# A change to a kernel

A Trainium2 kernel in raw Bass. Each change is traced through the code before it is run; then its result is given, and at the end why.

## The inputs

From the reference program:

~~~python
D_MODEL = 1024
BATCH = 1
SEQ = 256
DEPTH = 1
HEAD_DIM = 64
MOBA_HEADS = 8
MOBA_WIDTH = MOBA_HEADS * HEAD_DIM
MOBA_BLOCK = 256
MOBA_TOPK = 3
MOBA_Q_CHUNK = 16
DIFF_HEADS = 4
DIFF_QK_DIM = HEAD_DIM
DIFF_V_DIM = 2 * HEAD_DIM
DIFF_WIDTH = DIFF_HEADS * DIFF_V_DIM
MIX_WIDTH = MOBA_WIDTH + DIFF_WIDTH
IN_SPLITS = (MOBA_WIDTH, MOBA_WIDTH, MOBA_WIDTH,
             DIFF_HEADS * 2 * DIFF_QK_DIM, DIFF_HEADS * 2 * DIFF_QK_DIM, DIFF_WIDTH)
IN_COLS = sum(IN_SPLITS)
ATTN_Q_BLOCK = 128
ROPE_THETA = 10000.0
EPS = 1e-6
NEG_INF = -1e30
PEER_HEADS = 8
PEER_NKEYS = 128
PEER_EXPERTS = PEER_NKEYS * PEER_NKEYS
PEER_DK = 256
PEER_HALF = PEER_DK // 2
PEER_TOPK = 16
PEER_TOK_CHUNK = 128
MEM_LEN = 256
N_BRANCH = 3
MIX_W = D_MODEL // 2
CONV_K = 3
SB_HEADS = 8
SB_HEAD_DIM = MIX_W // SB_HEADS
SB_BLOCK = 128
RET_HEADS = 4
RET_HEAD_DIM = MIX_W // RET_HEADS
RET_CHUNK = 128
XA_HEADS = 4
XA_HEAD_DIM = D_MODEL // XA_HEADS
D_FF = 4 * D_MODEL
ROPE_BASE = 10000.0
def setup_inputs(seed=0):
    out = dict(first_inputs(seed))
    for name, value in second_inputs(seed + 1).items():
        if name != "x":
            out[name + "_2"] = value
    return out
def setup_inputs(seed=0):
    import zlib
    import numpy as np
    out = dict(_drawn_inputs(seed))
    spreads = {}
    factors = {'attn_norm': 3.49,
     'q_norm_moba': 6.968,
     'k_norm_moba': 8.0,
     'q_norm_diff': 8.0,
     'k_norm_diff': 8.0,
     'lambda_k1': 183.936,
     'lambda_q2': 7.039,
     'lambda_k2': 8.0,
     'moba_out_gain': 7.491,
     'diff_out_gain': 8.0,
     'ffn_norm': 8.0,
     'norm_mix_g_2': 3.257,
     'b_gate_2': 8.0,
     'conv_b_2': 7.764,
     'ret_norm_g_2': 8.0,
     'norm_xa_g_2': 8.0,
     'norm_mem_g_2': 8.0,
     'norm_mlp_g_2': 16.607,
     'final_g_2': 21.632,
     'lambda_q1': 64.0}
    for name, (base, spread) in spreads.items():
        noise = np.random.default_rng([zlib.crc32(name.encode()), seed]).standard_normal(out[name].shape)
        drawn = base * np.exp(spread * noise) if base else spread * noise
        out[name] = __import__('jax').numpy.asarray(drawn.astype(out[name].dtype))
    for name, factor in factors.items():
        out[name] = (out[name] * factor).astype(out[name].dtype)
    return out
~~~

## The kernel

This version passes the check below. Parts that the changes do not touch are left out, as marked.

~~~python
from contextlib import ExitStack
import numpy as np
import concourse.bass as bass
from concourse import mybir
F32 = mybir.dt.float32
F32R = mybir.dt.float32r
U32 = mybir.dt.uint32
ALU = mybir.AluOpType
ACT = mybir.ActivationFunctionType
AX = mybir.AxisListType.X
P = 128
D = 1024
KT = D // P
T = 256
TT = T // P
EPS = 1e-6
NEG = -1e30
LAMBDA_INIT = 0.2
RING = 4
# ... lines 20 to 29 stand in the diff
N_CHUNKS = 0
for _name, _n in STREAM:
    FIRST[_name] = N_CHUNKS
# ... lines 33 to 49 left out
for _name, _n in [("cos", 256), ("sin", 256), ("decay", 4 * SC), ("mask", SC), ("tri", 128), ("ones", 128)]:
    C3[_name] = (_c, _n)
# ... lines 52 to 64 stand in the diff
        for g in range(4):
            add((name, "hT", g))
# ... lines 67 to 71 left out
    def transposed(name, n, first):
        for c in range(n):
            add((name, c), first + 2 * c + 1)
# ... lines 75 to 78 left out
        for half in range(2):
            add(("qkT", g, half))
    for step in range(12 + 4):
# ... lines 82 to 91 left out
    for keys, _, _ in memory_work(16):
        for key, chunk in keys:
            add(key, chunk)
    for g in range(4):
# ... lines 96 to 111 stand in the diff
    for w in range(2):
# ... lines 113 to 148 left out
    norm("mlp")
    transposed("mlp_up", 16, FIRST["mlp_up"])
# ... lines 151 to 157 stand in the diff
DVE_CHUNKS = [FIRST["w_in"] + 4 * g + 7 for g in range(4)]
# ... lines 159 to 170 left out
def split_order():
    keys = []
    for name in ("attn", "mem", "mixT", "ffn", "mix", "reT", "sbT", "xa", "xo_h", "mlp"):
        if name in NORMS:
            keys += [(name, "hT", g) for g in range(4)]
# ... lines 176 to 182 stand in the diff
        def S(name):
            if name not in sems:
                sems[name] = ctx.enter_context(nc.semaphore(name))
            return sems[name]
        start = -(-nc.sbuf_base // 32) * 32
        place = [0]
        def tensor_at(name, shape, dtype, off):
            return nc.alloc_sbuf_tensor_at(name, [P] + shape, dtype, offset=start + 4 * off)
        def tensor(name, shape, dtype=F32):
            off = place[0]
            place[0] += -(-int(np.prod(shape)) // 8) * 8
            assert start + 4 * place[0] <= nc.sbuf_usable_end
            return tensor_at(name, shape, dtype, off)
        ring = tensor("ring", [RING, CHUNK])
        w_hi = tensor("w_hi", [RING, CHUNK], F32R)
        w_lo = tensor("w_lo", [RING, CHUNK], F32R)
        hT_at = place[0]
        hT_hi = tensor("hT_hi", [KT, T], F32R)
        hT_lo = tensor("hT_lo", [KT, T], F32R)
# ... lines 202 to 211 stand in the diff
        hid_hl = tensor_at("hidden_hl", [2, 32, T], F32R, arena_at + 16384)
# ... lines 213 to 225 stand in the diff
        used = [0]
        def stats(n):
            used[0] += n
            assert used[0] <= 512
            return stat[:, used[0] - n:used[0]]
        def tiles(ap, t=TT):
            return ap.rearrange("p (t n) -> p t n", t=t)
        ident = con("ident")
# ... lines 234 to 237 left out
        hT = [(hT_hi[:, k, :], hT_lo[:, k, :]) for k in range(KT)]
        xn = tiles(A(0, 2048))
# ... lines 240 to 253 left out
        hd_rs = [stats(16) for _ in range(4)]
        nmax, psums, prec = stats(32), stats(32), stats(32)
# ... lines 256 to 282 stand in the diff
        nat2 = [rq, rk, sv, rv, rg]
# ... lines 284 to 307 left out
        def open_bank(pe, key):
            n = at[key][0]
            if n >= 8:
                pe.wait_ge(bank_evacuated[n % 8], n // 8)
            return banks[n % 8]
        def take(eng, key):
            n, chunk, results, _ = at[key]
            if chunk is None:
                eng.wait_ge(result_done, results)
            else:
                eng.wait_ge(chunk_done, chunk + 1)
            return banks[n % 8]
        def evac_sem(key):
            return bank_evacuated[at[key][0] % 8]
# ... lines 322 to 327 stand in the diff
            def mark(self, ins):
                ins.then_inc(self.sem, 1)
                self.n += 1
            def sync(self):
                if self.n:
                    self.eng.wait_ge(self.sem, self.n)
            def link(self, ins):
                self.mark(ins)
                self.sync()
        split_at = split_order()
        def nat_keys(name):
            if name == "y":
                return [(("y", t, half), t, slice(512 * half, 512 * half + 512))
                        for t in range(TT) for half in range(2)]
            return [((name, n, t), t, slice(512 * n, 512 * n + 512)) for n in range(2) for t in range(TT)]
# ... lines 343 to 363 left out
        def _(pe):
            def weight(c, cols):
                return w_hi[:, c % RING, cols], w_lo[:, c % RING, cols]
            def wait_weight(c):
                pe.wait_ge(S("lo_made"), c + 1)
            def product(out_, stationary, moving, start, stop):
                pe.matmul(out_, stationary[0], moving[0], start=start, stop=False)
                pe.matmul(out_, stationary[0], moving[1], start=False, stop=False)
                return pe.matmul(out_, stationary[1], moving[0], start=False, stop=stop)
# ... lines 373 to 396 left out
            def transposed_into(out_, c, ready=None):
                for k in range(KT):
                    if ready and k % 2 == 0:
                        ready(k // 2)
                    mm = product(out_, weight(c, slice(k * P, (k + 1) * P)), h_(k), k == 0, k == KT - 1)
                mm.then_inc(chunk_done, 1)
            def transposed(name, pair, ready=None):
                bank = open_bank(pe, (name, pair))
                for j in range(2):
                    c = FIRST[name] + 2 * pair + j
                    wait_weight(c)
                    transposed_into(bank[:, j * T:(j + 1) * T], c, ready if j == 0 else None)
            def turn(key, parts):
                bank = open_bank(pe, key)
                for i, part in enumerate(parts):
                    mm = pe.transpose(bank[:, i * P:(i + 1) * P], part, ident)
                mm.then_inc(result_done, 1)
# ... lines 414 to 424 left out
            def normed(name):
                return lambda g: wait_evacuated(pe, (name, "hT", g))
# ... lines 427 to 486 left out
            for g in range(4):
                turn(("mixT", g), [att[:, t, k * P:(k + 1) * P] for k in (2 * g, 2 * g + 1) for t in range(TT)])
            for n in range(2):
# ... lines 490 to 566 stand in the diff
            for c in range(4):
                transposed("in_sqk", c)
            for w in range(2):
                pe.wait_ge(S("ret_roped"), w + 1)
                src = tiles((rqr, rkr)[w])
# ... lines 572 to 576 left out
            def score_T(key, kT_, qT_):
                bank = open_bank(pe, key)
                pe.matmul(bank[:, 0:T], kT_[:, 0:P], qT_, start=True, stop=True)
                pe.matmul(bank[:, T:SC], kT_[:, P:T], qT_[:, P:T], start=True, stop=True)\
                  .then_inc(result_done, 1)
# ... lines 582 to 682 left out
        def _(act):
            own = Own(act, "act_own")
            made = [0]
            def hi_parts(last):
                while made[0] <= min(last, N_CHUNKS - 1):
                    c = made[0]
                    act.wait_ge(slot_loaded[c % RING], 16 * (c // RING + 1))
                    if c >= RING:
                        act.wait_ge(chunk_done, c - RING + 1)
                    nc.scalar.activation(w_hi[:, c % RING, :], ring[:, c % RING, :], ACT.Copy)\
                      .then_inc(S("hi_made"), 1)
                    made[0] += 1
            def hi_before(key):
                last = at[key][3]
                hi_parts(last + RING - 1 if last >= 0 else 1)
            def copy_out(key, dst, scale=1.0, n=512, last=True, src=None):
                hi_before(key)
                bank = take(act, key)
                ins = nc.scalar.activation(dst, bank[:, 0:n] if src is None else src(bank), ACT.Copy, scale=scale)
                if last:
                    ins.then_inc(evac_sem(key), 1)
            def split_hi(key, dsts, gains=None):
                hi_before(key)
                bank = take(act, key)
                for i, dst in enumerate(dsts):
# ... lines 708 to 714 stand in the diff
                            act.wait_ge(S(f"x_loaded{t}"), 16)
                        nc.scalar.activation(junk[:, t, :], src[:, t, :], ACT.Square,
                                             accum_out=ss[name][:, 0, t:t + 1]).then_inc(S("sumsq"), 1)
                    return
# ... lines 719 to 724 stand in the diff
                            wait_evacuated(act, key)
                    cols = slice(512 * n, 512 * n + 512)
                    nc.scalar.activation(junk[:, t, cols], src[:, t, cols], ACT.Square,
                                         accum_out=ss[name][:, n, t:t + 1]).then_inc(S("sumsq"), 1)
# ... lines 729 to 732 left out
            act.dma_start(c1[:, :], c1_in).then_inc(S("c1_loaded"), 16)
# ... lines 734 to 737 left out
            nc.scalar.activation(lam[:, 2:4], lam[:, 0:2], ACT.Exp).then_inc(S("lam_exp"), 1)
            for n in range(6):
                for t in range(TT):
                    hi_before(("w_in", n, t))
                    bank = take(act, ("w_in", n, t))
                    if n < 4:
                        nc.scalar.activation(sq1[n][:, t * 512:(t + 1) * 512], bank[:, :], ACT.Square)\
                          .then_inc(S("squares"), 1)
# ... lines 746 to 779 left out
            nc.scalar.activation(xn, att, ACT.Square).then_inc(S("att_squares"), 1)
            memory_out(16)
            act.wait_ge(S("head_gain"), 1)
            for g in range(4):
                ks = (2 * g, 2 * g + 1)
                split_hi(("mixT", g), [hT[k] for k in ks], [ghead[:, k:k + 1] for k in ks])
            sumsq("ffn", xs, xn)
# ... lines 787 to 846 stand in the diff
# ... lines 847 to 854 left out
            for q in range(2):
# ... lines 856 to 859 left out
                nc.scalar.activation(e, e, ACT.Ln, bias=1.0).then_inc(S("log_ready"), 1)
# ... lines 861 to 905 left out
                ins.then_inc(evac_sem(("xs", h)), 1)
# ... lines 907 to 925 left out
        def _(pool):
# ... lines 927 to 948 left out
            def lo_part(slot, c):
                pool.wait_ge(S("hi_made"), c + 1)
                nc.gpsimd.tensor_tensor(w_lo[:, slot, :], ring[:, slot, :], w_hi[:, slot, :].bitcast(F32),
                                        ALU.subtract).then_inc(S("lo_made"), 1)
            def lo_parts(last):
                last = min(last, N_CHUNKS - 1)
                while made[0] <= last:
# ... lines 956 to 961 left out
                    elif made[0] in DVE_CHUNKS:
                        pool.wait_ge(S("lo_by_dve"), DVE_CHUNKS.index(made[0]) + 1)
                        nc.gpsimd.memset(lo_mark, 0.0).then_inc(S("lo_made"), 1)
                        made[0] += 1
                    else:
# ... lines 967 to 973 stand in the diff
# ... lines 974 to 978 left out
# ... lines 979 to 1007 stand in the diff
            for name in ("xa", "mlp", "final"):
                norm(name)
        @block.vector
        def _(dve):
            own = Own(dve, "dve_own")
            v = nc.vector
            def split_lo(key, dsts, gains=None):
                bank = take(dve, key)
                dve.wait_ge(S("split_hi"), split_at[key])
                for i, dst in enumerate(dsts):
                    b = bank[:, i * T:(i + 1) * T]
                    if gains is None:
                        ins = v.tensor_tensor(dst[1], b, dst[0].bitcast(F32), ALU.subtract)
                    else:
                        ins = v.scalar_tensor_tensor(dst[1], b, gains[i], dst[0].bitcast(F32), ALU.mult, ALU.subtract)
                ins.then_inc(evac_sem(key), 1)
            def scaled(name, t, src, dst):
                dve.wait_ge(S("rstd"), 2 * seq[name] + t + 1)
                v.tensor_scalar(dst[:, t, :], src[:, t, :], rstd[name][:, t:t + 1], None, ALU.mult)\
                 .then_inc(S("xn_ready"), 1)
# ... lines 1028 to 1031 left out
            def norm(name, src, dst, gcol):
                for t in range(TT):
                    scaled(name, t, src, dst)
                norm_low(name, gcol)
            def add(key, t, cols):
                v.tensor_tensor(xs[:, t, cols], xs[:, t, cols], take(dve, key)[:, :], ALU.add)\
                 .then_inc(evac_sem(key), 1)
# ... lines 1039 to 1107 left out
            for step in range(12 + 2):
# ... lines 1109 to 1135 left out
                if step >= 2:
# ... lines 1137 to 1145 left out
                    ins.then_inc(evac_sem(("pv", u)), 1)
# ... lines 1147 to 1161 left out
            for g in range(4):
                ks = (2 * g, 2 * g + 1)
# ... lines 1164 to 1169 stand in the diff
                own.sync()
# ... lines 1171 to 1262 stand in the diff
            sin = o_c3["sin"].rearrange("p (t n) -> p t n", t=TT)
# ... lines 1264 to 1394 left out
                v.scalar_tensor_tensor(y_out[:, t, :], xs[:, t, :], rstd["final"][:, t:t + 1], fgain,
                                       ALU.mult, ALU.mult).then_inc(S("y_ready"), 1)
# ... lines 1397 to 1403 left out
    cols = CHUNK * P // k
    w = w.reshape(k // P, P, n // cols, cols)
    return w.transpose(2, 1, 0, 3).reshape(-1, P, CHUNK)
def rows(vec):
    return np.broadcast_to(np.asarray(vec).reshape(1, -1), (P, np.asarray(vec).size))
# ... lines 1409 to 1420 left out
    diag = np.where(i[None, :] <= i[:, None], f(0), f(NEG))
# ... lines 1422 to 1433 left out
def kernel(**inputs):
# ... lines 1435 to 1438 left out
    w_in, w_in_2 = a["w_in"][0], a["w_in_2"][0]
    h = 512
# ... lines 1441 to 1454 stand in the diff
        "in_gate": transposed_chunks(w_in_2[:, 10 * h:]),
# ... lines 1456 to 1468 left out
        np.eye(P, dtype=f), rows(np.arange(P, dtype=f)), columns(a["attn_norm"]), columns(a["ffn_norm"]),
# ... lines 1470 to 1478 left out
    arrays = {
# ... lines 1480 to 1485 stand in the diff
    nc = bacc.Bacc("TRN2", target_bir_lowering=False, num_devices=1)
# ... lines 1487 to 1492 left out
~~~

## The check

Each version is built for the chip and then run in the instruction-level simulator with its race detector on. The run must end, and the outputs must be finite and agree with the reference within bounds. A version can fail by a data race, a semaphore race, a deadlock, NaN or inf, wrong values, a read of memory that it has not written, or a refusal by the build. The simulator fills memory that was never written with NaN and refuses most reads of bytes that still belong to an earlier tile.

## Change 1, to the kernel above

~~~diff
--- before.py
+++ after.py
@@ -20,10 +20,15 @@
 CHUNK = 1024
 SC = 384
 PEER_H, PEER_K, NKEY = 8, 16, 128
-EXPERT_CHUNKS = NKEY
-EXPS_AT = 80
-EARLY_CHUNKS = 96
-STREAM = [("w_in", 24), ("xk", 8), ("xv", 8), ("w_out", 8), ("query", 16), ("down", EXPERT_CHUNKS), ("up", EXPERT_CHUNKS),
+EXPERTS = NKEY * NKEY
+UNITS = TT * PEER_H
+SLOTS = UNITS * PEER_K
+BATCH = 4
+GATHERS = 13
+DIAGS = 8
+FIRST_LO = 10
+FIRST_GATHERS = 8
+STREAM = [("w_in", 24), ("xk", 8), ("xv", 8), ("w_out", 8), ("query", 16),
           ("in_nat", 20), ("in_sqk", 8), ("in_conv", 12), ("in_gate", 24), ("branch", 12), ("w_o", 8),
           ("xq", 8), ("xo", 8), ("mlp_up", 32), ("mlp_down", 32)]
 FIRST = {}
@@ -52,13 +57,13 @@
     _c += _n
 N_C3 = _c
 LAST = {_name: FIRST[_name] + _n - 1 for _name, _n in STREAM}
-BEFORE = {"ffn": "w_out", "mix": "up", "xa": "w_o", "mlp": "xo", "final": "mlp_down"}
+BEFORE = {"ffn": "w_out", "mix": "query", "xa": "w_o", "mlp": "xo", "final": "mlp_down"}
 HALVES = {"mix": [(0, 0), (1, 0), (0, 1), (1, 1)]}
 for _name in ("ffn", "xa", "mlp", "final"):
     HALVES[_name] = [(0, 0), (0, 1), (1, 0), (1, 1)]
 NORMS = ["attn", "mem", "ffn", "mix", "xa", "mlp", "final"]
 def plan():
-    order, passed = [], {}
+    order = []
     def add(key, chunk=None):
         order.append((key, chunk))
     def norm(name):
@@ -96,16 +101,14 @@
         add(("mixT", g))
     natural("w_out", 2, 4, FIRST["w_out"])
     norm("ffn")
-    transposed("query", 8, FIRST["query"])
-    for t in range(TT):
-        for q in range(4):
-            add(("sub", t, q))
-    passed[len(order)] = FIRST["down"] + EARLY_CHUNKS - 1
-    for g in range(2):
-        add(("slotT", g))
+    for h in range(PEER_H + 1):
+        if h < PEER_H:
+            add(("query", h), FIRST["query"] + 2 * h + 1)
+        if h > 0:
+            add(("sub", h - 1))
     for t in range(TT):
         for half in range(2):
-            add(("y", t, half), LAST["up"] if t else None)
+            add(("y", t, half))
     norm("mix")
     natural("in_nat", 5, 4, FIRST["in_nat"])
     transposed("in_sqk", 4, FIRST["in_sqk"])
@@ -151,7 +154,7 @@
     natural("mlp_down", 2, 16, FIRST["mlp_down"])
     table, results, last = {}, 0, -1
     for n, (key, chunk) in enumerate(order):
-        last = chunk if chunk is not None else passed.get(n, last)
+        last = chunk if chunk is not None else last
         results += chunk is None
         table[key] = (n, chunk, results, last)
     return table
@@ -176,7 +179,7 @@
         else:
             keys += [(name, g) for g in range(2 if name in ("reT", "sbT") else 4)]
     return {key: i + 1 for i, key in enumerate(keys)}
-def build(nc, x_in, mem_in, stream, sub_keys, c1_in, c2_in, c3_in, fg_in, out):
+def build(nc, x_in, mem_in, stream, sub_keys, experts, ffn_rows, c1_in, c2_in, c3_in, fg_in, out):
     at = plan()
     with ExitStack() as ctx:
         sems = {}
@@ -202,10 +205,10 @@
         xs = tensor("x_res", [TT, D])
         c1 = tensor("c1", [N_C1])
         stat = tensor("stat", [512])
-        slotT_mem = tensor("slotT", [4 * (T + 8)])
+        diag_mem = tensor("diag", [DIAGS * P])
         arena_at = place[0]
         arena = tensor("arena", [32768])
-        onehots_mem = tensor_at("onehot_rows", [2 * KT * T], F32, hT_at)
+        late_rows = tensor_at("late_rows", [2 * KT * T], F32, hT_at)
         conv_hl = tensor_at("conv_hl", [2, 4, T], F32R, arena_at + 23424)
         sb_hl = tensor_at("stick_hl", [2, 4, T], F32R, arena_at + 21376)
         re_hl = tensor_at("ret_hl", [2, 4, T], F32R, arena_at + 14848)
@@ -213,13 +216,9 @@
         banks = [ctx.enter_context(nc.psum_tensor(f"bank{b}", [P, 512], F32)) for b in range(8)]
         slot_loaded = [S(f"slot_loaded{s}") for s in range(RING)]
         bank_evacuated = [S(f"bank_evacuated{b}") for b in range(8)]
-        tile_banks = banks[RING:2 * RING]
-        assert all(at[("slotT", g)][0] % 8 < RING for g in range(2))
         chunk_done, result_done = S("chunk_done"), S("result_done")
         def A(off, n):
             return arena[:, off:off + n]
-        def Wk(off, n):
-            return A(EARLY_CHUNKS * T + off, n)
         def con(name):
             o, n = C1[name]
             return c1[:, o:o + n]
@@ -256,27 +255,31 @@
         lam = stats(8)
         o_ss, o_rs = stats(24), stats(24)
         ghead = stats(8)
-        scores = Wk(0, 4096).rearrange("p (t j n) -> p t j n", t=TT, j=16)
-        top_s = Wk(4096, 512).rearrange("p (t j n) -> p t j n", t=TT, j=16)
-        top_u = Wk(4608, 512).bitcast(U32).rearrange("p (t j n) -> p t j n", t=TT, j=16)
-        top_f = Wk(5120, 512).rearrange("p (t j n) -> p t j n", t=TT, j=16)
-        slotT = slotT_mem[:, :].rearrange("p (w t) -> p w t", w=4)
-        cand = Wk(0, 2048).rearrange("p (h n) -> p h n", h=8)
-        best_s = Wk(2048, 256).rearrange("p (t h n) -> p t h n", t=TT, h=8)
-        pos_u = Wk(2304, 256).bitcast(U32).rearrange("p (t n) -> p t n", t=TT)
-        half_u = Wk(2560, 512).bitcast(U32).rearrange("p (w t n) -> p w t n", w=2, t=TT)
-        half_f = Wk(3072, 512).rearrange("p (w t n) -> p w t n", w=2, t=TT)
-        slots = Wk(3584, 512)
-        slot_i = slots.rearrange("p (w t n) -> p w t n", w=2, t=TT)
-        gates = Wk(2304, 256).rearrange("p (t n) -> p t n", t=TT)
-        gsum = stats(32)
-        tok_slots = stats(4).rearrange("p (b w) -> p b w", b=2)
-        onehotA = onehots_mem[:, 0:1024].rearrange("p (b t n) -> p b t n", b=2, t=4)
-        onehotB = onehots_mem[:, 1024:2048].rearrange("p (b t n) -> p b t n", b=2, t=4)
-        sq_rows = onehots_mem[:, 2048:3072].rearrange("p (b n) -> p b n", b=4)
-        queryT = A(4096, 4096).rearrange("p (j t) -> p j t", j=16)
+        gain_rows = A(2048, 1024)
+        dot_junk = [A(2048, 1024), A(3072, 1024)]
+        queryT = A(4096, 4096).rearrange("p (h w t) -> p h w t", h=8, w=2)
         subk = A(8192, 2048).rearrange("p (j n) -> p j n", j=16)
-        S_by_tok = arena[:, :].rearrange("p (j t) -> p j t", t=T)
+        scores = A(10240, 4096).rearrange("p (h t w n) -> p h t w n", h=8, t=TT, w=2)
+        top_s = A(14336, 32).rearrange("p (w n) -> p w n", w=2)
+        top_u = A(14368, 32).bitcast(U32).rearrange("p (w n) -> p w n", w=2)
+        top_f = A(14400, 32).rearrange("p (w n) -> p w n", w=2)
+        pos_u = A(14432, 16).bitcast(U32)
+        half_u = A(14464, 32).bitcast(U32).rearrange("p (w n) -> p w n", w=2)
+        half_f = A(14496, 32).rearrange("p (w n) -> p w n", w=2)
+        slot_i = A(14528, 32).rearrange("p (w n) -> p w n", w=2)
+        w_slot = A(14560, 16)
+        gelus = A(14576, 16)
+        cand = A(14592, 256)
+        same = A(14848, 512)
+        best_s = A(15360, 256).rearrange("p (u n) -> p u n", u=UNITS)
+        expert_u = A(15616, 256).bitcast(U32)
+        gates = A(15872, 256)
+        dots = A(16128, 256)
+        neg_best, gsum, grec = stats(UNITS), stats(UNITS), stats(UNITS)
+        diag = diag_mem[:, :].rearrange("p (b n) -> p b n", b=DIAGS)
+        rows_buf = [A(16384 + 2048 * i, 2048) for i in range(8)] + [A(4096 + 2048 * i, 2048) for i in range(3)] \
+            + [late_rows[:, 2048 * i:2048 * i + 2048] for i in range(2)]
+        assert len(rows_buf) == GATHERS
         z2 = A(0, 8 * SC).rearrange("p (h n) -> p h n", h=8)
         ebuf = A(3072, 8 * SC).rearrange("p (h n) -> p h n", h=8)
         sv, rq, rk, rv, rg = (tiles(A(6144 + 1024 * i, 1024)) for i in (2, 0, 1, 3, 4))
@@ -322,6 +325,12 @@
         def wait_evacuated(eng, key):
             n = at[key][0]
             eng.wait_ge(bank_evacuated[n % 8], n // 8 + 1)
+        def used_by(eng, slot):
+            n_tile = PEER_H * PEER_K
+            if slot % n_tile == n_tile - 1:
+                eng.wait_ge(result_done, at[("y", slot // n_tile, 1)][2])
+            else:
+                eng.wait_ge(S("slot_used"), slot - slot // n_tile + 1)
         class Own:
             def __init__(self, eng, name):
                 self.eng, self.sem, self.n = eng, S(name), 0
@@ -490,77 +499,35 @@
                 natural("w_out", 4, n, h_, FIRST["w_out"],
                         (lambda g: wait_evacuated(pe, ("mixT", g))) if n == 0 else None)
             norm("ffn", xn)
-            for c in range(8):
-                transposed("query", c, normed("ffn") if c == 0 else None)
             pe.wait_ge(S("subk_loaded"), 16)
-            for c in range(8):
-                wait_evacuated(pe, ("query", c))
+            def sub_scores(h):
+                wait_evacuated(pe, ("query", h))
+                bank = open_bank(pe, ("sub", h))
+                for t in range(TT):
+                    for w in range(2):
+                        i = 2 * t + w
+                        mm = pe.matmul(bank[:, i * P:(i + 1) * P], queryT[:, h, w, t * P:(t + 1) * P],
+                                       subk[:, 2 * h + w, :], start=True, stop=True)
+                mm.then_inc(result_done, 1)
+            for h in range(PEER_H + 1):
+                if h < PEER_H:
+                    transposed("query", h, normed("ffn") if h == 0 else None)
+                if h > 0:
+                    sub_scores(h - 1)
             for t in range(TT):
-                for q in range(4):
-                    bank = open_bank(pe, ("sub", t, q))
-                    for i in range(4):
-                        mm = pe.matmul(bank[:, i * P:(i + 1) * P], queryT[:, 4 * q + i, t * P:(t + 1) * P],
-                                       subk[:, 4 * q + i, :], start=True, stop=True)
-                    mm.then_inc(result_done, 1)
-            for t in range(TT):
-                for q in range(4):
-                    wait_evacuated(pe, ("sub", t, q))
-            def down_four(it):
-                for s in range(RING):
-                    pe.wait_ge(S("lo_made"), it * RING + (FIRST["down"] + s + 1))
-                    if not (isinstance(it, int) and it == 0):
-                        pe.wait_ge(S("gelu_done"), it * RING + (s - RING + 1))
-                    transposed_into(tile_banks[s][:, 0:T], s)
-            down_four(0)
-            with pe.Fori(1, EARLY_CHUNKS // RING) as it:
-                down_four(it)
-            pe.wait_ge(S("slots_ready"), 1)
-            turn(("slotT", 0), [slot_i[:, w, t, :] for w in range(2) for t in range(TT)])
-            turn(("slotT", 1), [gates[:, t, :] for t in range(TT)])
-            with pe.Fori(EARLY_CHUNKS // RING, EXPERT_CHUNKS // RING) as it:
-                down_four(it)
-            pe.wait_ge(S("gelu_done"), EXPERT_CHUNKS)
-            def gate_pair(it):
-                for b in range(2):
-                    later = not (isinstance(it, int) and it == 0)
-                    for who in ("dve_rows", "act_rows", "pool_rows"):
-                        pe.wait_ge(S(who), it * 2 + (b + 1))
-                    if later:
-                        pe.wait_ge(S("gated"), it * 2 + (b - 1))
-                    for i in range(4):
-                        mm = pe.matmul(banks[b][:, i * P:(i + 1) * P], onehotA[:, b, i, :], onehotB[:, b, i, :],
-                                       start=True, stop=True)
-                    mm.then_inc(S("gate_mats"), 1)
-            gate_pair(0)
-            with pe.Fori(1, T // 8) as it:
-                gate_pair(it)
-            y_banks = [[open_bank(pe, ("y", t, half)) for half in range(2)] for t in range(TT)]
-            pe.wait_ge(S("gated"), T // 4)
-            def up_tile(s, t, first, last):
-                for half in range(2):
-                    mm = product(y_banks[t][half][:, :], [part[:, t * P:(t + 1) * P] for part in hT[s]],
-                                 weight(s, slice(half * 512, (half + 1) * 512)), first, last)
-                    if last and t == 0:
-                        mm.then_inc(result_done, 1)
-                return mm
-            def up_ready(it, s):
-                pe.wait_ge(S("lo_made"), it * RING + (FIRST["up"] + s + 1))
-                pe.wait_ge(S("S_split"), it * RING + (s + 1))
-            def up_four(it):
-                for s in range(RING):
-                    up_ready(it, s)
-                    for t in range(TT):
-                        mm = up_tile(s, t, isinstance(it, int) and s == 0, False)
-                    mm.then_inc(chunk_done, 1)
-            n_up = EXPERT_CHUNKS // RING
-            up_four(0)
-            with pe.Fori(1, n_up - 1) as it:
-                up_four(it)
-            for s in range(RING):
-                up_ready(n_up - 1, s)
-                up_tile(s, 0, False, s == RING - 1)
-            for s in range(RING):
-                up_tile(s, 1, False, s == RING - 1).then_inc(chunk_done, 1)
+                y_banks = [open_bank(pe, ("y", t, half)) for half in range(2)]
+                n_tile = PEER_H * PEER_K
+                for i in range(n_tile):
+                    slot = t * n_tile + i
+                    pe.wait_ge(S("diag_made"), slot + 1)
+                    for half in range(2):
+                        mm = pe.matmul(y_banks[half][:, :], diag[:, slot % DIAGS, :],
+                                       rows_buf[slot % GATHERS][:, D + 512 * half:D + 512 * half + 512],
+                                       start=(i == 0), stop=(i == n_tile - 1))
+                        if i == n_tile - 1:
+                            mm.then_inc(result_done, 1)
+                    if i < n_tile - 1:
+                        mm.then_inc(S("slot_used"), 1)
             norm("mix", xn)
             for n in range(5):
                 natural("in_nat", 4, n, h_, FIRST["in_nat"], normed("mix") if n == 0 else None)
@@ -708,7 +675,7 @@
                     ins = nc.scalar.activation(dst[0], bank[:, i * T:(i + 1) * T], ACT.Copy,
                                                scale=1.0 if gains is None else gains[i])
                 ins.then_inc(S("split_hi"), 1)
-            def sumsq(name, src, junk):
+            def sumsq(name, src, junk, of=range(TT)):
                 if name not in HALVES:
                     for t in range(TT):
                         if name == "attn":
@@ -719,6 +686,8 @@
                 last = LAST[BEFORE[name]]
                 hi_parts(last - 1)
                 for i, (n, t) in enumerate(HALVES[name]):
+                    if t not in of:
+                        continue
                     hi_parts(last - 1 if i < 2 and name != "mix" else last if t == 0 else last + RING - 1)
                     for key, tile, cols in nat_keys(ADDED[name]):
                         if tile == t and cols.start == 512 * n:
@@ -787,60 +756,43 @@
             norm_out("ffn", con("g_ffn"))
             act.wait_ge(S("kv_parked"), 16 * 8)
             act.dma_start(subk, sub_keys).then_inc(S("subk_loaded"), 16)
-            for c in range(8):
-                copy_out(("query", c), queryT[:, 2 * c:2 * c + 2, :])
-            for t in range(TT):
-                for q in range(4):
-                    copy_out(("sub", t, q), scores[:, t, 4 * q:4 * q + 4, :])
-            hi_parts(FIRST["down"] + RING - 1)
-            def high_four(it, first, gelu):
-                for s in range(RING):
-                    act.wait_ge(slot_loaded[s], it * 16 + 16 * (first // RING + 2))
-                    act.wait_ge(chunk_done, it * RING + (first + s + 1))
-                    nc.scalar.activation(w_hi[:, s, :], ring[:, s, :], ACT.Copy).then_inc(S("hi_made"), 1)
-                    if gelu:
-                        nc.scalar.activation(arena[:, bass.ds(it * (RING * T) + s * T, T)], tile_banks[s][:, 0:T],
-                                             ACT.Gelu).then_inc(S("gelu_done"), 1)
-            with act.Fori(0, EXPS_AT // RING) as it:
-                high_four(it, FIRST["down"], True)
-            act.wait_ge(S("gate_args"), 1)
-            nc.scalar.activation(gates, best_s.rearrange("p t h n -> p t (h n)"), ACT.Exp).then_inc(S("gate_exps"), 1)
-            with act.Fori(EXPS_AT // RING, EARLY_CHUNKS // RING) as it:
-                high_four(it, FIRST["down"], True)
-            made[0] = FIRST["down"] + EARLY_CHUNKS + RING
-            copy_out(("slotT", 0), slotT[:, 0:2, 0:T], src=lambda bank: tiles(bank[:, :]))
-            copy_out(("slotT", 1), slotT[:, 2, 0:T], n=T, last=False)
-            copy_out(("slotT", 1), slotT[:, 3, 0:T], n=T, scale=-1.0)
-            with act.Fori(EARLY_CHUNKS // RING, EXPERT_CHUNKS // RING) as it:
-                high_four(it, FIRST["down"], True)
-            def squares(it, step):
-                for i in range(2):
-                    ins = nc.scalar.activation(sq_rows[:, step % 4, i * P:(i + 1) * P], con("iota"), ACT.Square,
-                                               scale=-1.0, bias=slotT[:, 1, bass.ds(it * 16 + (4 * step + i), 1)])
-                ins.then_inc(S("act_squares"), 1)
-            def rows_i2(it):
-                first = isinstance(it, int) and it == 0
-                for step in range(4):
-                    if not first or step >= 3:
-                        act.wait_ge(S("act_rows"), it * 4 + (step - 2))
-                    squares(it, step + 1)
-                    if not first or step >= 2:
-                        act.wait_ge(S("gate_mats"), it * 4 + (step - 1))
-                    act.wait_ge(S("act_squares"), it * 4 + (step + 1))
-                    for i in range(2):
-                        tok = bass.ds(it * 16 + (4 * step + i), 1)
-                        ins = nc.scalar.activation(onehotB[:, step % 2, i, :], sq_rows[:, step, i * P:(i + 1) * P],
-                                                   ACT.Relu, scale=slotT[:, 3, tok], bias=slotT[:, 2, tok])
-                    ins.then_inc(S("act_rows"), 1)
-            act.wait_ge(chunk_done, LAST["down"] + 1)
-            squares(0, 0)
-            rows_i2(0)
-            with act.Fori(1, T // 16) as it:
-                rows_i2(it)
-            with act.Fori(0, EXPERT_CHUNKS // RING - 1) as it:
-                high_four(it, FIRST["up"], False)
-            made[0] = FIRST["up"] + EXPERT_CHUNKS
-            sumsq("mix", xs, xn)
+            act.dma_start(gain_rows, ffn_rows).then_inc(S("gain_loaded"), 16)
+            for h in range(PEER_H + 1):
+                if h < PEER_H:
+                    copy_out(("query", h), queryT[:, h, :, :])
+                if h > 0:
+                    copy_out(("sub", h - 1), scores[:, h - 1, :, :, :])
+            hi_parts(LAST["query"] + RING)
+            def gate_exps(u):
+                act.wait_ge(S("gate_args"), u + 1)
+                nc.scalar.activation(gates[:, 16 * u:16 * u + 16], best_s[:, u, :], ACT.Exp,
+                                     bias=neg_best[:, u:u + 1], accum_out=gsum[:, u:u + 1])\
+                  .then_inc(S("gate_exps"), 1)
+            def weigh(slot):
+                act.wait_ge(S("dots"), slot + BATCH)
+                g = gelus[:, slot % 16:slot % 16 + BATCH]
+                own.link(nc.scalar.activation(g, dots[:, slot:slot + BATCH], ACT.Gelu))
+                act.wait_ge(S("gates_ready"), slot // PEER_K + 1)
+                for i in range(slot, slot + BATCH):
+                    own.mark(nc.scalar.activation(w_slot[:, i % 16:i % 16 + 1], gelus[:, i % 16:i % 16 + 1],
+                                                  ACT.Copy, scale=gates[:, i:i + 1]))
+                own.sync()
+                for i in range(slot, slot + BATCH):
+                    if i >= DIAGS:
+                        used_by(act, i - DIAGS)
+                    nc.scalar.activation(diag[:, i % DIAGS, :], ident, ACT.Copy,
+                                         scale=w_slot[:, i % 16:i % 16 + 1]).then_inc(S("diag_made"), 1)
+            for u in range(UNITS):
+                if u == 0:
+                    for first in range(2):
+                        gate_exps(first)
+                for b in range(PEER_K // BATCH):
+                    weigh(u * PEER_K + b * BATCH)
+                    if b == 2 and u + 2 < UNITS:
+                        gate_exps(u + 2)
+                    if u == PEER_H and b == 3:
+                        sumsq("mix", xs, xn, (0,))
+            sumsq("mix", xs, xn, (1,))
             for a, first, w in c3_parts:
                 act.dma_start(A(a, w), c3_in[:, first:first + w]).then_inc(S("c3_loaded"), 16)
             norm_out("mix", con("g_mix"))
@@ -967,7 +919,6 @@
                         lo_part(made[0] % RING, made[0])
                         made[0] += 1
             own.link(nc.gpsimd.memset(minus_half, -0.5))
-            nc.gpsimd.memset(slotT[:, :, T:T + 8], 0.0)
             norm("attn")
             for g in range(4):
                 lo_parts(FIRST["w_in"] + 4 * (g + 1) - 1 + RING + 1)
@@ -979,29 +930,25 @@
             rsqrt(o_rs[:, 0:16], o_ss[:, 0:16], 1.0 / 64, S("att_rstd"))
             rsqrt(o_rs[:, 16:24], o_ss[:, 16:24], 1.0 / 128, S("att_rstd"))
             norm("ffn")
-            lo_parts(LAST["down"] + 2)
-            def copy_token(it, step):
-                nc.gpsimd.tensor_copy(tok_slots[:, step % 2, :], slotT[:, 1:3, bass.ds(it * 8 + (4 * step + 3), 1)]
-                                      .rearrange("p w o -> p (w o)")).then_inc(S("token_copied"), 1)
-            def token_rows(it):
-                for b in range(2):
-                    if not (isinstance(it, int) and it == 0):
-                        pool.wait_ge(S("gate_mats"), it * 2 + (b - 1))
-                    pool.wait_ge(S("token_copied"), it * 2 + (b + 1))
-                    if not (isinstance(it, int) and it == 0 and b == 0):
-                        pool.wait_ge(S("pool_rows"), it * 2 + b)
-                    copy_token(it, b + 1)
-                    tok = tok_slots[:, b, :]
-                    nc.gpsimd.tensor_scalar(onehotB[:, b, 3, :], con("iota"), tok[:, 0:1], tok[:, 1:2],
-                                            ALU.is_equal, ALU.mult).then_inc(S("pool_rows"), 1)
-            for g in range(2):
-                wait_evacuated(pool, ("slotT", g))
-            copy_token(0, 0)
-            pool.wait_ge(chunk_done, LAST["down"] + 1)
-            token_rows(0)
-            with pool.Fori(1, T // 8) as it:
-                token_rows(it)
-            norm("mix")
+            lo_parts(FIRST["query"] + FIRST_LO - 1)
+            def gather(slot):
+                u, b = slot // PEER_K, slot % GATHERS
+                pool.wait_ge(S("experts_ready"), u + 1)
+                if slot >= GATHERS:
+                    used_by(pool, slot - GATHERS)
+                elif slot >= 8:
+                    wait_evacuated(pool, ("sub", PEER_H - 1))
+                nc.gpsimd.indirect_dma_start(
+                    out=rows_buf[b], out_offset=None, in_=experts,
+                    in_offset=bass.IndirectOffsetOnAxis(ap=expert_u[:, slot:slot + 1], axis=0))\
+                  .then_inc(S(f"rows_landed{b}"), 16)
+            for slot in range(SLOTS):
+                if slot == FIRST_GATHERS:
+                    lo_parts(LAST["query"] + RING)
+                if slot == (PEER_H + 2) * PEER_K:
+                    norm_tile("mix", 0)
+                gather(slot)
+            norm_tile("mix", 1)
             lo_parts(FIRST["in_gate"] + 11 + RING + 4)
             pool.wait_ge(S("ret_sums"), 1)
             rsqrt(r_rs, r_ss, 1.0 / 128, S("ret_rstd"))
@@ -1164,6 +1111,9 @@
                 split_lo(("mixT", g), [hT[k] for k in ks], [ghead[:, k:k + 1] for k in ks])
             add_and_scale("ffn", lambda t: scaled("ffn", t, xs, xn))
             norm_low("ffn", con("g_ffn"))
+            dve.wait_ge(S("gain_loaded"), 16)
+            for t in range(TT):
+                own.mark(v.tensor_tensor(xn[:, t, :], xn[:, t, :], gain_rows, ALU.mult))
             def top16(vals, best, idx):
                 own.link(v.max(best[:, 0:8], vals))
                 own.mark(v.max_index(idx[:, 0:8], best[:, 0:8], vals))
@@ -1171,92 +1121,77 @@
                 own.link(v.match_replace(vals, best[:, 0:8], vals, -3.0e38))
                 own.link(v.max(best[:, 8:16], vals))
                 own.mark(v.max_index(idx[:, 8:16], best[:, 8:16], vals))
-            for t in range(TT):
-                for j in range(16):
-                    wait_evacuated(dve, ("sub", t, j // 4))
-                    top16(scores[:, t, j, :], top_s[:, t, j, :], top_u[:, t, j, :])
-            own.sync()
-            own.link(v.tensor_copy(top_f, top_u))
-            for t in range(TT):
-                ts = top_s[:, t].rearrange("p (h w) n -> p h w n", w=2)
-                for h in range(8):
-                    own.mark(v.tensor_tensor(cand[:, h, :].rearrange("p (a b) -> p a b", a=16),
-                                             ts[:, h, 0, :].unsqueeze(2).to_broadcast([P, 16, 16]),
-                                             ts[:, h, 1, :].unsqueeze(1).to_broadcast([P, 16, 16]), ALU.add))
+            def select(u):
+                t, h = u // PEER_H, u % PEER_H
+                wait_evacuated(dve, ("sub", h))
                 own.sync()
-                for h in range(8):
-                    top16(cand[:, h, :], best_s[:, t, h, :], pos_u[:, t, h * 16:(h + 1) * 16])
+                for w in range(2):
+                    top16(scores[:, h, t, w, :], top_s[:, w, :], top_u[:, w, :])
                 own.sync()
-                own.mark(v.tensor_scalar(half_u[:, 0, t, :], pos_u[:, t, :], 4, None, ALU.logical_shift_right))
-                own.mark(v.tensor_scalar(half_u[:, 1, t, :], pos_u[:, t, :], 15, None, ALU.bitwise_and))
+                own.mark(v.tensor_copy(top_f, top_u))
+                own.link(v.tensor_tensor(cand.rearrange("p (a b) -> p a b", a=16),
+                                         top_s[:, 0, :].unsqueeze(2).to_broadcast([P, 16, 16]),
+                                         top_s[:, 1, :].unsqueeze(1).to_broadcast([P, 16, 16]), ALU.add))
+                top16(cand, best_s[:, u, :], pos_u)
                 own.sync()
-                own.link(v.tensor_copy(half_f[:, :, t, :], half_u[:, :, t, :]))
-                tf = top_f[:, t].rearrange("p (h w) n -> p h w n", w=2)
+                own.mark(v.tensor_scalar(half_u[:, 0, :], pos_u, 4, None, ALU.logical_shift_right))
+                own.mark(v.tensor_scalar(half_u[:, 1, :], pos_u, 15, None, ALU.bitwise_and))
+                v.tensor_scalar(neg_best[:, u:u + 1], best_s[:, u, 0:1], -1.0, None, ALU.mult)\
+                 .then_inc(S("gate_args"), 1)
+                own.sync()
+                own.link(v.tensor_copy(half_f, half_u))
                 for w in range(2):
-                    for h in range(8):
-                        eq = cand[:, h, :].rearrange("p (k a) -> p k a", k=16)
-                        own.mark(v.tensor_tensor(eq, half_f[:, w, t, h * 16:(h + 1) * 16].unsqueeze(2)
-                                                 .to_broadcast([P, 16, 16]),
-                                                 con("iota")[:, 0:16].unsqueeze(1).to_broadcast([P, 16, 16]),
-                                                 ALU.is_equal))
-                    own.sync()
-                    for h in range(8):
-                        eq = cand[:, h, :].rearrange("p (k a) -> p k a", k=16)
-                        own.mark(v.tensor_tensor(eq, eq, tf[:, h, w, :].unsqueeze(1).to_broadcast([P, 16, 16]),
-                                                 ALU.mult))
-                    own.sync()
-                    own.link(v.tensor_reduce(slot_i[:, w, t, :], cand.rearrange("p h (k a) -> p (h k) a", a=16),
-                                             AX, ALU.add))
-            bs = best_s.rearrange("p t h n -> p (t h) n")
-            own.link(v.tensor_copy(gsum[:, 0:16].unsqueeze(2), bs[:, :, 0:1]))
-            v.tensor_tensor(bs, bs, gsum[:, 0:16].unsqueeze(2).to_broadcast([P, 16, 16]), ALU.subtract)\
-             .then_inc(S("gate_args"), 1)
-            dve.wait_ge(S("gate_exps"), 1)
-            gt = gates.rearrange("p t (h n) -> p (t h) n", n=16)
-            own.link(v.tensor_reduce(gsum[:, 0:16], gt, AX, ALU.add))
-            own.link(v.reciprocal(gsum[:, 16:32], gsum[:, 0:16]))
-            v.tensor_tensor(gt, gt, gsum[:, 16:32].unsqueeze(2).to_broadcast([P, 16, 16]), ALU.mult)\
-             .then_inc(S("slots_ready"), 1)
-            for g in range(2):
-                wait_evacuated(dve, ("slotT", g))
-            def onehot_rows(it, b):
-                if not (isinstance(it, int) and it == 0):
-                    dve.wait_ge(S("gate_mats"), it * 2 + (b - 1))
-                v.tensor_tensor(onehotA[:, b], con("iota").unsqueeze(1).to_broadcast([P, 4, P]),
-                                slotT[:, 0, bass.ds(it * 8 + 4 * b, 4)].unsqueeze(2).to_broadcast([P, 4, P]),
-                                ALU.is_equal)
-                tok = bass.ds(it * 8 + (4 * b + 2), 1)
-                ins = v.tensor_scalar(onehotB[:, b, 2, :], con("iota"), slotT[:, 1, tok], slotT[:, 2, tok],
-                                      ALU.is_equal, ALU.mult)
-                ins.then_inc(S("dve_rows"), 1)
-            def apply_gates(it, step, b):
-                dve.wait_ge(S("gate_mats"), it * 2 + (step + 1))
-                s4 = S_by_tok[:, :, bass.ds(it * 8 + 4 * step, 4)]
-                v.tensor_tensor(s4, s4, banks[b][:, :].rearrange("p (t j) -> p j t", t=4), ALU.mult)\
-                 .then_inc(S("gated"), 1)
-            dve.wait_ge(chunk_done, LAST["down"] + 1)
-            onehot_rows(0, 0)
-            onehot_rows(0, 1)
-            apply_gates(0, 0, 0)
-            with dve.Fori(1, T // 8) as it:
-                onehot_rows(it, 0)
-                apply_gates(it, -1, 1)
-                onehot_rows(it, 1)
-                apply_gates(it, 0, 0)
-            apply_gates(T // 8 - 1, 1, 1)
-            dve.wait_ge(S("gated"), T // 4)
-            def split_four(it):
-                for s in range(RING):
-                    if not (isinstance(it, int) and it == 0):
-                        dve.wait_ge(chunk_done, it * RING + (FIRST["up"] + s - RING + 1))
-                    tile = arena[:, bass.ds(it * (RING * T) + s * T, T)]
-                    v.tensor_scalar(hT[s][0], tile, 1.0, None, ALU.mult).then_inc(S("S_hi"), 1)
-                    dve.wait_ge(S("S_hi"), it * RING + (s + 1))
-                    v.tensor_tensor(hT[s][1], tile, hT[s][0].bitcast(F32), ALU.subtract).then_inc(S("S_split"), 1)
-            split_four(0)
-            with dve.Fori(1, EXPERT_CHUNKS // RING) as it:
-                split_four(it)
-            add_and_scale("mix", lambda t: scaled("mix", t, xs, xn))
+                    own.mark(v.tensor_tensor(same[:, 256 * w:256 * w + 256].rearrange("p (k a) -> p k a", k=16),
+                                             half_f[:, w, :].unsqueeze(2).to_broadcast([P, 16, 16]),
+                                             con("iota")[:, 0:16].unsqueeze(1).to_broadcast([P, 16, 16]),
+                                             ALU.is_equal))
+                own.sync()
+                for w in range(2):
+                    eq = same[:, 256 * w:256 * w + 256].rearrange("p (k a) -> p k a", k=16)
+                    own.mark(v.tensor_tensor(eq, eq, top_f[:, w, :].unsqueeze(1).to_broadcast([P, 16, 16]), ALU.mult))
+                own.sync()
+                own.link(v.tensor_reduce(slot_i.rearrange("p w n -> p (w n)"),
+                                         same.rearrange("p (k a) -> p k a", a=16), AX, ALU.add))
+                v.scalar_tensor_tensor(expert_u[:, 16 * u:16 * u + 16], slot_i[:, 0, :], float(NKEY), slot_i[:, 1, :],
+                                       ALU.mult, ALU.add).then_inc(S("experts_ready"), 1)
+            def finish_gates(u):
+                dve.wait_ge(S("gate_exps"), u + 1)
+                own.link(v.reciprocal(grec[:, u:u + 1], gsum[:, u:u + 1]))
+                g = gates[:, 16 * u:16 * u + 16]
+                v.tensor_scalar(g, g, grec[:, u:u + 1], None, ALU.mult).then_inc(S("gates_ready"), 1)
+            def dot(slot):
+                b = slot % GATHERS
+                dve.wait_ge(S(f"rows_landed{b}"), 16 * (slot // GATHERS + 1))
+                if slot >= 2:
+                    dve.wait_ge(S("dots"), slot - 1)
+                v.tensor_tensor_reduce(out=dot_junk[slot % 2], in0=xn[:, slot // (PEER_H * PEER_K), :], in1=rows_buf[b][:, 0:D],
+                                       scale=1.0, scalar=0.0, op0=ALU.mult, op1=ALU.add,
+                                       accum_out=dots[:, slot:slot + 1]).then_inc(S("dots"), 1)
+            mix = {(cols.start // 512, t): (key, t, cols) for key, t, cols in nat_keys("y")}
+            def mix_add(t):
+                for n in range(2):
+                    add(*mix[n, t])
+            def mix_scale(t):
+                for n in range(2):
+                    wait_evacuated(dve, mix[n, t][0])
+                scaled("mix", t, xs, xn)
+            for u in range(2):
+                select(u)
+            for u in range(2):
+                finish_gates(u)
+            for u in range(UNITS):
+                for k in range(PEER_K):
+                    if k == PEER_K // 2 and u + 2 < UNITS:
+                        select(u + 2)
+                    if k == PEER_K // 2 and u == PEER_H:
+                        mix_add(0)
+                    dot(u * PEER_K + k)
+                if u + 2 < UNITS:
+                    finish_gates(u + 2)
+                if u == PEER_H + 1:
+                    mix_scale(0)
+            mix_add(1)
+            mix_scale(1)
             norm_low("mix", con("g_mix"))
             dve.wait_ge(S("c3_loaded"), 16 * len(c3_parts))
             cos = o_c3["cos"].rearrange("p (t n) -> p t n", t=TT)
@@ -1441,14 +1376,10 @@
     cut = [w_in[:, h * i:h * i + h] for i in (0, 1, 3, 4, 2, 5)]
     seg = [w_in_2[:, h * i:h * i + h] for i in range(10)]
     cb, cc, ch, sq, sk, sv, rq, rk, rv, rg = seg
-    down = a["peer_down"][0].reshape(NKEY, EXPERT_CHUNKS, KT, P)
-    up = a["peer_up"][0].reshape(NKEY, EXPERT_CHUNKS, CHUNK)
     parts = {
         "w_in": natural_chunks(np.concatenate(cut, 1)),
         "w_out": natural_chunks(a["w_out"][0]),
         "query": transposed_chunks(a["peer_query"][0]),
-        "down": down.transpose(1, 3, 2, 0).reshape(-1, P, CHUNK),
-        "up": up.transpose(1, 0, 2),
         "in_nat": natural_chunks(np.concatenate([rq, rk, sv, rv, rg], 1)),
         "in_sqk": transposed_chunks(np.concatenate([sq, sk], 1)),
         "in_conv": transposed_chunks(np.concatenate([cb, cc, ch], 1)),
@@ -1480,6 +1411,7 @@
         "x": tokens(a["x"][0]).reshape(P, TT, D), "mem": tokens(a["mem_2"][0]).reshape(P, TT, D),
         "stream": np.concatenate([parts[name] for name, _ in STREAM]),
         "sub_keys": a["peer_sub_keys"][0].reshape(16, NKEY, P).transpose(2, 0, 1),
+        "experts": np.concatenate([a["peer_down"][0], a["peer_up"][0]], 1), "ffn_rows": rows(a["ffn_norm"]),
         "c1": c1, "c2": c2, "c3": c3, "fgain": rows(a["final_g_2"]),
     }
     arrays = {k: np.ascontiguousarray(v) for k, v in arrays.items()}
~~~

### Trace

1. Hunks in order.
 - Constants: `down` and `up` leave `STREAM`; `GATHERS = 13`, `DIAGS = 8`, `BATCH = 4` arrive.
 - `BEFORE["mix"]` becomes `query`.
 - `plan`: keys become query(h), sub(h-1), then y(t, half), with no chunk on y.
 - `build` gains `experts` and `ffn_rows`.
 - Memory: `slotT` becomes `diag`, `onehot_rows` becomes `late_rows`, and new arena views and `rows_buf` appear.
 - `used_by` is new, over `slot_used` and `result_done`.
 - PE: interleaved sub scores, then 256 slots of two diagonal matmuls.
 - ACT: `sumsq` takes `of`; `gate_exps` and `weigh` are new.
 - Pool: a memset is removed, and 256 indirect gathers are added with `rows_landed{b}`.
 - DVE: gain multiply, `select`, `finish_gates`, `dot`, `mix_add`, `mix_scale`.
 - Host: an `experts` table of down and up side by side, plus `ffn_rows`.

2. Arena offsets. xn is 0–2048, gain_rows and dot_junk[0] are 2048–3072, dot_junk[1] is 3072–4096, queryT is 4096–8192, subk is 8192–10240 and scores is 10240–14336. Then top_s 14336, top_u 14368, top_f 14400, pos_u 14432–14448, half_u 14464, half_f 14496, slot_i 14528, w_slot 14560–14576, gelus –14592, cand –14848, same –15360, best_s –15616, expert_u –15872, gates –16128, dots –16384. Eight row buffers fill 16384–32768. Three more cover 4096–10240, and two lie in `late_rows`, 4096 words, equal to hT_hi plus hT_lo. `diag` takes 1024 words where slotT took 1056. stats grows by 48-36=12; its total is partly unseen, so the 512 assertion cannot be added up.

3. May gathers 8–12 overwrite queryT, subk or hT while PE reads them? `elif slot >= 8: wait_evacuated(pool, ("sub", PEER_H - 1))`. That copy took the result of sub 7, which PE issued after query(7). The Trainium skill's TensorE page says matmuls complete in program order, so all of those reads are over. Gathers 0–7 wait for `experts_ready`, which needs a sub result, which needs `subk_loaded`, issued after `kv_parked`. The parked memory is therefore released.

4. Start-up deadlock? Pool makes lo parts up to FIRST+9, then blocks on gather 0. select(0) needs sub(0), which needs query chunks 0–3 only. ACT at query(1) makes hi up to FIRST+6, needing chunk FIRST+2 done, which is query(1)'s own first chunk. select(0) posts `experts_ready`=1, gathers 0–7 all have u=0, and Pool then resumes lo parts to LAST+4. ACT's `hi_parts(LAST["query"] + RING)` needs chunk_done LAST+1, which PE delivers. No cycle here.

5. PE banks. Plan order query0, query1, sub0, ..., query7, sub6, sub7 equals the PE loop. y(t,0) and y(t,1) take separate banks, each with `start=(i == 0)` and its own group. In tile 1 PE writes two other banks while DVE reads tile 0's, so no bank is shared.

6. `used_by`. Slot 0 gives 1, slot 126 gives 127. Slot 127 waits `result_done` of y(0,1), because PE does not bump `slot_used` there. Slot 128 gives 128-1+1=128, and 127 increments came from tile 0 plus this one. Slot 254 gives 254. The half-1 matmul carries the increment and comes last, so both reads are finished.

7. Steady loop. Gather 13 waits slot 0 used, which needs diag_made 1, `dots` 4 and gates_ready 1. DVE has done finish_gates(0) and (1) before dot(0). Middle: dot(40) needs gather 40, used(27), diag 28, dots 28, gates_ready 2. All lie behind DVE's position. At k=8 of u DVE runs select(u+2); ACT runs gate_exps(u+2) after dots 16u+12; DVE waits for it only after dot 16u+15. For u=13 this is unit 15, and the last two units add none.

8. ACT `weigh`. At i=8 it waits for slot 0 to be used, whose diagonal already exists. gelus and w_slot use i%16; `own.link` and `own.sync` order gelu, weight and diagonal. Diag buffer i%8 is rewritten only after PE has left it. `ACT.Copy` with a per-partition scale is a form already used by `split_hi`.

9. The row buffer has another reader: DVE's dot on the down half. Reuse waits only on PE. PE slot s waited `diag_made` s+1, ACT made that after `dots` covered s, so the DVE read precedes it. `rows_landed{b}` is one semaphore per buffer, and its next DMA follows the previous landing through the same chain. The DMA page's shared-semaphore hazard does not arise.

10. xn in place. `v.tensor_tensor(xn[:, t, :], xn[:, t, :], gain_rows, ALU.mult)` follows `norm_low`, whose transposed results must be taken before splitting, so PE has finished reading xn (`norm_low`'s body is left out). select(0)'s `own.sync` finishes the multiply before dot(0) writes junk over gain_rows. Junk buffers alternate and wait `dots` slot-1, so the write two back is complete.

11. Inside select: top16 has links and syncs; top_f is copied and cand formed, then linked. cand and `same` are separate. half_u to half_f to the equality masks to the multiply to the reduce are each synced. best_s is complete before neg_best. The VectorE page warns that a same-engine read-after-write needs a wait; every dependent pair has one. slot_i is rewritten only after many later own waits in the next select.

12. Values. Sub bank column group 2t+w matches scores [t, w]. Position>>4 and &15 choose halves; the reduce over 32 groups gives [w, k]; index = i0*128+i1, at most 16383, exact in fp32. experts rows are down then up; dot reads 0:D, PE reads D onward. diag.T @ rows gives weight times row per token. gates are exp(best-max) times reciprocal of gsum. The product of the normalised xn and the gain matches the hT path's gained value.

13. Mix overlap. DVE at u=8, k=8 has done dots 0–135, so slot 127's diagonal can be made (dots 128, gates_ready 8). mix_add(0) then takes y(0). ACT's `sumsq(...,(0,))` after weigh(140) writes xn[:,0], no longer read by dots ≥128. Its `hi_parts` arguments are at most LAST+3, already made. Pool runs `norm_tile("mix", 0)` before gather 160, while ACT needs only dots 144. DVE scales tile 0 after dot 159, needing gathers ≤159. The circle stays open. Tile 1 comes after dots 256, so its junk write is safe. HALVES order gives tile 0 first, so the sumsq count order is unchanged.

14. Was `norm_tile` defined? Its lines are left out, as is the body of Pool's `norm`; nothing printed contradicts it. The c3 loads overwrite the arena only after both y tiles are evacuated; the late_rows region is rewritten by split_hi only after PE's transposes, which follow all slots.

15. Operands: `indirect_dma_start` is on gpsimd, the engine the DMA page names, 128 indices per DMA from a uint32 column, destination SBUF. `tensor_tensor_reduce` reads two SBUF inputs from the same start partition. The Trainium skill does not say more on that form. The host dictionary order matches the new `build` parameters.

16. Weighing: no printed fault was met. The riskiest access is gather s+13 over buffer s%13, closed by `used_by(pool, slot - GATHERS)` together with ACT's `dots` wait. The remaining doubt is the unseen `norm_tile`, the stats total and builder acceptance of the new calls. The forecast is a pass.

Verdict before the run: it passes the check (chance of passing: 77 in 100).

### Result

The version passed the check. It also gave the right result on a Trainium2 chip.

## Why change 1 passed

A near version failed with a data race:

~~~text
RaceCondition: Single-core race (core 0)
WRITE(arena_58) without proper synchronization with prior op WRITE(arena_58) which is DVE instruction #282, but this WRITE is only synchronized with DVE instructions through #280.
Prior Instruction I-10720 : DVE TENSOR_TENSOR_REDUCE wait:S[rows_landed0]>=16 out=[dt.float32@arena_58_set+3072:[[32768, 128], [1, 1024]], dt.float32@arena_58_set+16128:[[32768, 128], [1, 1]]] in=[dt.float32@arena_58_set:[[32768, 128], [1, 1024]], dt.float32@arena_58_set+16384:[[32768, 128], [1, 1024]], 0, 1] isa_opcode=174 verify=True op_name=TENSOR_TENSOR_REDUCE rd1_en=True subdim=0 shape=CustomDveShape.TTSS imm2=0.0 row=1 perf_max=0 stateful=False 
[cut]
~~~

From that version to this one (the hunks that bear on the fault; 2 others are left out):

~~~diff
--- before.py
+++ after.py
@@ -256,5 +256,6 @@
         o_ss, o_rs = stats(24), stats(24)
         ghead = stats(8)
-        gain_rows, dot_junk = A(2048, 1024), A(3072, 1024)
+        gain_rows = A(2048, 1024)
+        dot_junk = [A(2048, 1024), A(3072, 1024)]
         queryT = A(4096, 4096).rearrange("p (h w t) -> p h w t", h=8, w=2)
         subk = A(8192, 2048).rearrange("p (j n) -> p j n", j=16)
@@ -1162,11 +1163,14 @@
                 b = slot % GATHERS
                 dve.wait_ge(S(f"rows_landed{b}"), 16 * (slot // GATHERS + 1))
-                v.tensor_tensor_reduce(out=dot_junk, in0=xn[:, slot // (PEER_H * PEER_K), :], in1=rows_buf[b][:, 0:D],
+                if slot >= 2:
+                    dve.wait_ge(S("dots"), slot - 1)
+                v.tensor_tensor_reduce(out=dot_junk[slot % 2], in0=xn[:, slot // (PEER_H * PEER_K), :], in1=rows_buf[b][:, 0:D],
                                        scale=1.0, scalar=0.0, op0=ALU.mult, op1=ALU.add,
                                        accum_out=dots[:, slot:slot + 1]).then_inc(S("dots"), 1)
             mix = {(cols.start // 512, t): (key, t, cols) for key, t, cols in nat_keys("y")}
-            def mix_tile(t):
+            def mix_add(t):
                 for n in range(2):
                     add(*mix[n, t])
+            def mix_scale(t):
                 for n in range(2):
                     wait_evacuated(dve, mix[n, t][0])
~~~

The easiest place to break was the unused full-size output of each dot. Every `tensor_tensor_reduce` writes 1024 words that nobody reads, so no data dependency orders two of those writes.

In the near version all dots wrote one `dot_junk`, `A(3072, 1024)`. The second dot waited only on its own row buffer. The message fits: a WRITE of arena_58 is "only synchronized with DVE instructions through #280" while the prior write, #282, is a TENSOR_TENSOR_REDUCE with output at +3072 and accumulator at +16128. Offset 16128 is `dots` column 0, so the prior instruction is slot 0's dot. The later instruction is not named; likely it is slot 1's dot.

This version has `dot_junk = [A(2048, 1024), A(3072, 1024)]`, indexed by `slot % 2`, and `if slot >= 2: dve.wait_ge(S("dots"), slot - 1)`. Slot 2 waits for dots 1, which is slot 0 finished; slot 3 waits for 2. Consecutive dots use different kilowords. Slot 0 writes over `gain_rows` only after the multiplies, which `own.sync()` in `select(0)` completes.

The rule, from the message: on DVE, same-engine program order alone does not order two writes of one place. The VectorE page warns likewise for a same-engine read after write.

The trace in hindsight. The forecast was right. Step 10 decided it: alternating buffers, a wait for `slot-1`, and the gain multiply finished first.

Step 4 holds in "ACT at query(1) makes hi up to FIRST+6, needing chunk FIRST+2 done": `last` for query(1) is FIRST+3, plus RING-1 gives FIRST+6, which waits chunk_done FIRST+3; that is chunk FIRST+2 done. Step 13 holds in "ACT's `sumsq(...,(0,))` after weigh(140)": the call comes after u=8, b=3, which is slot 8*16+12=140. 

Steps 2, 10 and 14 rested on left-out lines: the stats total, `norm_low`, and `norm_tile`. The pass settles the build doubts about the stats total, `norm_tile` and the new calls.

To carry over. When a VectorE instruction's full-size output is only scratch, check that successive writes of it are ordered by a completion wait or an explicit drain, or fall in different buffers, with the wait distance matching the buffer count.
